# A change to a kernel

A Trainium2 kernel in raw Bass. Each change is traced through the code before it is run; then its result is given, and at the end why.

## The inputs

From the reference program:

~~~python
D_MODEL = 1024
BATCH = 1
SEQ = 256
DEPTH = 2
GRID_W = 64
CTX_LEN = 256
HEAD_DIM = 64
MLA_HEADS = D_MODEL // (2 * HEAD_DIM)
MLA_Q_RANK = 3 * D_MODEL // 8
MLA_KV_RANK = D_MODEL // 4
MLA_NOPE = HEAD_DIM
MLA_ROPE = HEAD_DIM // 2
MLA_QK = MLA_NOPE + MLA_ROPE
MLA_V = HEAD_DIM
NA_HEADS = D_MODEL // (2 * HEAD_DIM)
NA_WIN_ROWS = 8
NA_WIN_COLS = 16
D_IN = MLA_Q_RANK + MLA_KV_RANK + MLA_ROPE + 3 * NA_HEADS * HEAD_DIM
ROPE_THETA = 10000.0
Q_BLOCK = 128
CONV_WIDTH = 31
PEER_HEADS = 8
PEER_N_KEYS = 128
PEER_N_EXPERTS = PEER_N_KEYS * PEER_N_KEYS
PEER_TOPK = 16
PEER_KEY_DIM = 256
PEER_TOKEN_BLOCK = 128
EPS = 1e-6
CHUNK = 64
RMS_EPS = 1e-6
D_FF = 2816
DA_HEADS = 4
DA_HEAD_DIM = 64
DA_V_DIM = 2 * DA_HEAD_DIM
DA_WIDTH = DA_HEADS * DA_V_DIM
ML_HEADS = 4
ML_QK_DIM = 64
ML_V_DIM = 128
ML_WIDTH = ML_HEADS * ML_V_DIM
ML_CONV = 4
ML_QK_COLS = 2 * ML_HEADS * ML_QK_DIM
MIX_WIDTH = DA_WIDTH + ML_WIDTH
SPLIT_IDX = tuple(int(s) for s in np.cumsum(COLS)[:-1])
def setup_inputs(seed=0):
    out = dict(first_inputs(seed))
    for name, value in second_inputs(seed + 1).items():
        if name != "x":
            out[name + "_2"] = value
    return out
def setup_inputs(seed=0):
    import zlib
    import numpy as np
    out = dict(_drawn_inputs(seed))
    spreads = {}
    factors = {'g_norm1': 2.741,
     'mla_g_qa': 8.0,
     'mla_g_kva': 4.627,
     'mla_g_q': 8.0,
     'mla_g_k': 8.0,
     'na_g_q': 8.0,
     'na_g_k': 8.0,
     'na_rpb': 6.724,
     'conv_b_pw1': 18.234,
     'conv_b_ln': 8.297,
     'ml_conv_b_2': 7.95,
     'g_norm2': 3.027,
     'conv_b_dw': 8.0,
     'conv_g_ln': 2.979,
     'conv_b_pw2': 3.104}
    for name, (base, spread) in spreads.items():
        noise = np.random.default_rng([zlib.crc32(name.encode()), seed]).standard_normal(out[name].shape)
        drawn = base * np.exp(spread * noise) if base else spread * noise
        out[name] = jnp.asarray(drawn.astype(out[name].dtype))
    for name, factor in factors.items():
        out[name] = (out[name] * factor).astype(out[name].dtype)
    return out
~~~

## The kernel

This version passes the check below. Parts that the changes do not touch are left out, as marked.

~~~python
import itertools
import math
from collections import namedtuple
from contextlib import ExitStack
import numpy as np
import concourse.bass as bass
from concourse import mybir
F32 = mybir.dt.float32
F32R = mybir.dt.float32r
U32 = mybir.dt.uint32
ALU = mybir.AluOpType
ACT = mybir.ActivationFunctionType
AX_X = mybir.AxisListType.X
P = 128
D = 1024
KC = D // P
T = 256
TB = T // P
S2 = 2 * T
GRID_W = 64
H = 8
NOPE, ROPE = 64, 32
QK = NOPE + ROPE
WIN_COLS, WIN_ROWS = 16, 8
TAPS = 31
NKEY = 128
TOPK = 16
# ... lines 28 to 33 left out
LAYERS = 2
THETA = 10000.0
# ... lines 36 to 40 left out
HALF = D // 2
# ... lines 42 to 48 left out
WAVE = 32
WAVES = T // WAVE
GROUP_HEADS = P // WAVE
WAVE_GROUPS = H // GROUP_HEADS
# ... lines 53 to 66 stand in the diff
ADA_PARTS = [(0, 0, 4), (0, 4, 12), (1, 0, 4), (1, 4, 12)]
# ... lines 68 to 71 left out
ALL_PICKS = LAYERS * PICKS
# ... lines 73 to 76 left out
AHEAD = 4
# ... lines 78 to 80 left out
    at, out = 0, {}
# ... lines 82 to 92 left out
    at, out = 0, {}
# ... lines 94 to 158 left out
def gather_order():
    order = {"pe": {}, "act": {}, "dve": {}, "pool": {}}
    def put(what, *which, **beats):
        for engine, beat in beats.items():
            order[engine].setdefault(beat, []).append((what, *which))
    for m in range(2 * H):
        put("query", 0, 0, m, pe=-1, act=-1)
# ... lines 166 to 172 stand in the diff
    put("exps", 1, act=5)
# ... lines 174 to 180 left out
    for k in range(LATE_ROWS):
# ... lines 182 to 224 stand in the diff
        end = WAVE_PICKS * (v + 1)
        put("fold", v, act=end, pe=end + 1, dve=end + 2)
# ... lines 227 to 267 left out
        before, plan.bank_set = plan.bank_set, banks
# ... lines 269 to 318 left out
    for beat in range(FIRST_BEAT, END_BEAT):
# ... lines 320 to 375 left out
def bass_two_blocks(nc, stream, mod_rows_in, c_rows, x_cols, ctx_cols, cols_in, const_in, tab_attn, tab_mix, rpb_windows, keys_in, gain_rows,
# ... lines 377 to 380 left out
    with ExitStack() as ctx:
        def sb(name, shape, dt=F32):
            return ctx.enter_context(nc.sbuf_tensor(name, shape, dt))
        def sem(name):
            return ctx.enter_context(nc.semaphore(name))
        weights = sb("weights", [P, SLOTS, D])
# ... lines 387 to 393 stand in the diff
        a_hi = sb("a_hi", [P, KC, T], F32R)
# ... lines 395 to 399 left out
        mod = sb("mod", [P, LAYERS, 48, 2])
        gain = sb("gain", [P, 5, KC])
        cond = sb("cond", [P, KC, COL_WIDTH])
        mod_rows = sb("mod_rows", [P, 4, HALF])
        rstd = sb("rstd", [P, 2, T])
        small = sb("small", [P, 256])
        arena = sb("arena", [P, T * NKEY])
        ps = ctx.enter_context(nc.psum_tensor("ps", [P, 8, 512], F32))
# ... lines 408 to 413 stand in the diff
        def bank(pr):
            return ps[:, pr.bank, :]
        def y_tok(b):
            return ps[:, 2 * b:2 * b + 2, :].rearrange("p b n -> p (b n)")
        def col(name, k=0, n=1, rows=slice(0, P)):
            return cols[rows, COL[name][0] + k:COL[name][0] + k + n]
        def const(name, rows=slice(0, P), a=0, b=None):
            first, n = CON[name]
            return con[rows, first + a:first + (n if b is None else b)]
# ... lines 423 to 454 left out
                  for name in ("ctx", "pt") for e in range(2)]
# ... lines 456 to 465 stand in the diff
        score = R["s"].rearrange("p (r e k) -> p r e k", r=2, e=2)
        score2 = R["s2"].rearrange("p (e k) -> p e k", e=2)
        top_v = R["tv"].rearrange("p (e k) -> p e k", e=2)
        top_i = R["ti"].bitcast(U32).rearrange("p (e k) -> p e k", e=2)
        top_f = R["tf"].rearrange("p (e k) -> p e k", e=2)
        cand, cand2, best, best_p = R["cand"], R["cand2"], R["bv"], R["bp"].bitcast(U32)
        ab_u = R["ab"][:, 0:2 * TOPK].bitcast(U32).rearrange("p (e k) -> p e k", e=2)
        ab_f = R["ab"][:, 2 * TOPK:4 * TOPK].rearrange("p (e k) -> p e k", e=2)
# ... lines 474 to 482 stand in the diff
            r = k % PAIR_RING
            return arena_pairs[:, r, :] if r < ARENA_PAIRS else held_pairs[:, r - ARENA_PAIRS, :]
        def u_of(k):
# ... lines 486 to 491 stand in the diff
        padded = R["pad"].rearrange("p (c t) -> p c t", c=KC)
        tap_diags = R["taps"].rearrange("p (r n) -> p r n", r=TAP_DIAGS)
        acc = R["acc"].rearrange("p (c t) -> p c t", c=KC)
        squares = R["sqr"].rearrange("p (c t) -> p c t", c=KC)
        sig = R["sg"].rearrange("p (b t) -> p b t", b=2)
        pw_tmp = R["tmp"].rearrange("p (b t) -> p b t", b=2)
        M = carve([("z", 16 * T), ("vd", TB * 512), ("vl", TB * 512), ("tab", 6 * T), ("rt", 2 * 2 * T),
# ... lines 499 to 515 left out
        conv = M["cv"].rearrange("p (c t) -> p c t", c=4)
# ... lines 517 to 530 left out
        W_BASE, F_BASE = {}, {}
# ... lines 532 to 534 left out
        SPLIT_BASE, PART_BASE = {}, {}
# ... lines 536 to 559 left out
        dve_order = sem("dve_order")
# ... lines 561 to 565 left out
        late_landed = [sem(f"late_landed{r}") for r in range(2)]
# ... lines 567 to 572 stand in the diff
        late_added = sem("late_added")
# ... lines 574 to 585 left out
        logits_ready = sem("logits_ready")
# ... lines 587 to 589 left out
        expert_ready = sem("expert_ready")
# ... lines 591 to 597 stand in the diff
        gate_set = sem("gate_set")
        block_squared = sem("block_squared")
# ... lines 600 to 605 stand in the diff
        gated_ready = sem("gated_ready")
        taps_copied = sem("taps_copied")
        tap_done = sem("tap_done")
        centred = sem("centred")
        conv_act = sem("conv_act")
# ... lines 611 to 641 left out
        def wait_product(eng, pr, i=0, back=0):
            sems = tile_done if pr.on_tile else bank_ready
            eng.wait_ge(sems[pr.unit], pr.ready_per * i + (pr.ready - back * pr.ready_per))
        def wait_taken(eng, pr, i=0):
            eng.wait_ge(bank_taken[pr.bank], pr.use + pr.per * i)
# ... lines 647 to 655 left out
        def taken(ins, pr):
            ins.then_inc(bank_taken[pr.bank], 1)
# ... lines 658 to 663 stand in the diff
                     "conv0": GLU_COLS[0], "next0": OUT_COLS[0], "conv1": GLU_COLS[1], "next1": OUT_COLS[1]}
# ... lines 665 to 667 left out
        block_cols = [slice(P * b, P * (b + 1)) for b in range(TB)]
        def width(cols_of):
            return cols_of.stop - cols_of.start
# ... lines 671 to 776 left out
        def _(act):
# ... lines 778 to 821 left out
            def shift(key, dst, shift_col):
                for c in range(KC):
                    act.wait_ge(scaled_ready, FEEDS[key] - KC + c + 1)
                    act.activation(dst(c), dst(c), ACT.Identity, bias=shift_col(c)).then_inc(a_ready, 1)
# ... lines 826 to 988 left out
            def gather():
                pl = PL["gather", 0]
                def pick(k):
                    at = k % PICKS
                    one = slice(at, at + 1)
                    act.wait_ge(dot_done, k + 1)
# ... lines 995 to 1006 stand in the diff
                    pr = pl["query", l, b, m]
                    copy_product(pr, pq[:, m, part], bank(pr)[:, 0:width(part)])
                def scores(c):
# ... lines 1010 to 1018 left out
                def exps(c):
                    act.wait_ge(logits_ready, c + 1)
# ... lines 1021 to 1023 left out
                def new_keys(_):
# ... lines 1025 to 1037 stand in the diff
                        wait_product(act, pl["fold", v - 1])
                    act.activation(y_wave, ps[:, v % 2, :], ACT.Copy).then_inc(y_copied, 1)
                def conv_squares(b):
                    for v in range(WAVES // 2):
                        wait_taken(act, pl["fold", WAVES // 2 * b + v])
                    square_block(f"conv{b}")
                def conv_sum(b):
# ... lines 1045 to 1059 stand in the diff
                        if k >= TAP_DIAGS:
                            chunk, tap = divmod(k - TAP_DIAGS, TAPS)
                            if tap < TAPS - 1:
                                act.wait_ge(tap_used, (TAPS - 1) * chunk + tap + 1)
                            else:
                                wait_product(act, pl["taps", chunk // len(TAPPED), TAPPED[chunk % len(TAPPED)]])
                        act.activation(tap_diags[:, k % TAP_DIAGS, :], const("ident"), ACT.Copy,
                                       scale=col("w_dw", TAPS * c + j)).then_inc(tap_diag, 1)
                def tap_out(b, c):
                    pr = pl["taps", b, c]
                    n = width(OUT_COLS[b])
                    wait_product(act, pr)
# ... lines 1072 to 1087 stand in the diff
                def next_sum(b):
# ... lines 1089 to 1095 stand in the diff
                shift("first", lambda c: a_in[:, c, block_cols[0]], lambda c: mod[:, 0, 24 + c, 0:1])
# ... lines 1097 to 1103 stand in the diff
                        pick(beat)
# ... lines 1105 to 1290 left out
        def _(pe):
# ... lines 1292 to 1300 left out
            def linear(t, dst, rhs, i=0, start=True, chunks=None, a=0, b=P):
                loaded(t, i)
                for k in range(KC):
                    if chunks is not None:
                        pe.wait_ge(a_ready, chunks - KC + k + 1)
                    ins = pe.matmul(dst, wt(t, k, a, b), rhs(k), start=(k == 0), stop=(k == KC - 1))
                return ins
# ... lines 1308 to 1546 left out
            def last_matrices(pl, i, outs, counts, gated_before):
# ... lines 1548 to 1554 left out
                for n, o in enumerate(outs):
                    for half in range(2):
# ... lines 1557 to 1574 stand in the diff
                    claim(pr)
# ... lines 1576 to 1620 left out
                def block_sum(pr, key):
                    n = width(norm_cols[key])
                    pe.wait_ge(block_squared, BLOCK_SQUARED[key])
                    sum_squares(pr, lambda k: squares[:, k, 0:n], KC)
                def conv_sum(b):
# ... lines 1626 to 1634 stand in the diff
                    pr = pl["taps", b, c]
                    out_cols = OUT_COLS[b]
                    if part == 0:
                        pe.wait_ge(gated_ready, KC * b + PW1_ORDER.index(c) + 1)
                        claim(pr)
                    for j in range(part * TAP_PART, min(TAPS, (part + 1) * TAP_PART)):
# ... lines 1641 to 1646 left out
                            ins.then_inc(tap_used, 1)
# ... lines 1648 to 1661 stand in the diff
                    if m == 0:
                        pe.wait_ge(conv_act, KC * (b + 1))
                    claim(pr)
                    linear(t, bank(pr)[:, 0:width(OUT_COLS[b])], lambda k: a_in[:, k, OUT_COLS[b]]) \
                        .then_inc(tile_done[t.unit], 1)
                def next_sum(b):
                    block_sum(pl["next_sum", b], f"next{b}")
                steps = {"query": query, "scores": scores, "rows": rows, "late": late, "late_norm": late_norm,
# ... lines 1670 to 1677 stand in the diff
                    if b == TB - 1:
                        wait_taken(pe, pl["fold", ALL_WAVES - 1])
# ... lines 1680 to 1846 left out
        def _(dve):
            order = {"n": 0, "i": None, "per": 0}
            def link(ins):
                ins.then_inc(dve_order, 1)
                order["n"] += 1
                n = order["n"]
                dve.wait_ge(dve_order, n if order["i"] is None else order["i"] * order["per"] + n)
# ... lines 1854 to 1901 left out
            def inverse(key, pr):
                r = rstd[:, NORM_SLOT[key], norm_cols[key]]
                wait_taken(dve, pr)
                return r
# ... lines 1906 to 1967 left out
            def apply_norm(key, pr, src, g, dst, signal):
                r = inverse(key, pr)
                for c in range(KC):
                    dve.scalar_tensor_tensor(out=dst(c), in0=src(c), scalar=g(c), in1=r, op0=ALU.mult,
                                             op1=ALU.mult).then_inc(signal, 1)
            def attn():
# ... lines 1974 to 2063 left out
                for m, pr in enumerate(pl["out"]):
                    wait_product(dve, pr)
                    x = h_res[:, m, block_cols[0]]
                    taken(dve.scalar_tensor_tensor(out=x, in0=bank(pr)[:, 0:P], scalar=mod[:, 0, 16 + m, 0:1],
                                                   in1=x, op0=ALU.mult, op1=ALU.add), pr)
# ... lines 2069 to 2078 stand in the diff
                    link(ins)
                    for values, scratch, top, index in rows:
                        dve.max_index(index[:, 0:8], top[:, 0:8], values)
                    for values, scratch, top, index in rows:
                        ins = dve.match_replace(scratch, top[:, 0:8], values, LOWEST)
                    link(ins)
                    for values, scratch, top, index in rows:
                        ins = dve.max(top[:, 8:16], scratch)
                    link(ins)
# ... lines 2088 to 2117 stand in the diff
                                             op1=ALU.add).then_inc(expert_ready, 1)
                def settle(c):
                    at = c % GROUPS
                    part = gate[:, TOPK * at:TOPK * (at + 1)]
# ... lines 2122 to 2128 stand in the diff
                    if k % WAVE_PICKS == 0:
                        wait_taken(dve, pl["rows", v][1])
                    u = u_of(k)
                    dve.wait_ge(pair_landed[k % PAIR_RING], landed(k))
# ... lines 2133 to 2136 left out
                def late(m):
# ... lines 2138 to 2141 left out
                    dve.scalar_tensor_tensor(out=x, in0=bank(pr)[:, P * (m % 4):P * (m % 4 + 1)],
                                             scalar=mod[:, 0, 16 + m, 0:1], in1=x, op0=ALU.mult,
                                             op1=ALU.add).then_inc(late_added, 1)
                    if m % 4 == 3:
# ... lines 2146 to 2157 stand in the diff
                    dve.memset(padded[:, :, half + T:PAD], 0.0)
                def fold(v):
# ... lines 2160 to 2183 stand in the diff
                    dve.sem_inc(gated_ready, 1)
# ... lines 2185 to 2191 stand in the diff
                            w = col("w_dw", TAPS * c + j)
                            if j == 0:
                                ins = dve.tensor_scalar(to, x, w, col("b_dw", c), ALU.mult, ALU.add)
                            else:
                                dve.wait_ge(tap_done, tapped[0] - len(chunks) + 1)
# ... lines 2197 to 2200 left out
                def mean(b):
# ... lines 2202 to 2208 left out
                    dve.sem_inc(centred, 1)
# ... lines 2210 to 2233 stand in the diff
                for beat in range(FIRST_BEAT, END_BEAT):
# ... lines 2235 to 2468 left out
    part = w[:, P * m:P * (m + 1)]
# ... lines 2470 to 2485 left out
    at = [0]
    def put(tile):
        stream[at[0]] = tile
        at[0] += 1
# ... lines 2490 to 2500 left out
    for first in (672, 1184):
# ... lines 2502 to 2512 left out
        for beat in range(FIRST_BEAT, END_BEAT):
# ... lines 2514 to 2554 left out
    def put(name, v, k=0, row=0):
        a = COL[name][0] + k
        out[row:row + v.shape[0], a:a + v.shape[1]] = v
    feat = lambda v: v.reshape(-1, P).T
    one = lambda v: v.reshape(-1, 1)
# ... lines 2560 to 2586 left out
    def put(name, v, row=0):
        a = CON[name][0]
        con[row:row + v.shape[0], a:a + v.shape[1]] = v
# ... lines 2590 to 2608 left out
    row, column = (t // GRID_W).astype(np.float32), (t % GRID_W).astype(np.float32)
    inv = (1.0 / (THETA ** (np.arange(ROPE // 4, dtype=np.float32) / (ROPE // 4)))).astype(np.float32)
    ang = np.concatenate([row[:, None] * inv, column[:, None] * inv], axis=1).T
    tab_attn = np.zeros((P, 2 * T + TB * T), np.float32)
    for half in range(2):
# ... lines 2614 to 2616 left out
    first = np.clip(t % GRID_W - WIN_COLS // 2, 0, GRID_W - WIN_COLS)[:, None]
# ... lines 2618 to 2620 left out
    inv = (THETA ** (-np.arange(0, 64, 2, dtype=np.float32) / 64)).astype(np.float32)
# ... lines 2622 to 2668 left out
~~~

## The check

Each version is built for the chip and then run in the instruction-level simulator with its race detector on. The run must end, and the outputs must be finite and agree with the reference within bounds. A version can fail by a data race, a semaphore race, a deadlock, NaN or inf, wrong values, a read of memory that it has not written, or a refusal by the build. The simulator fills memory that was never written with NaN and refuses most reads of bytes that still belong to an earlier tile.

## Change 1, to the kernel above

~~~diff
--- before.py
+++ after.py
@@ -53,14 +53,21 @@
 GROUPS = WAVES * WAVE_GROUPS
 WAVE_PICKS = WAVE_GROUPS * TOPK
 PICKS = GROUPS * TOPK
-GLU_COLS = [slice(0, 128), slice(128, 256)]
-OUT_COLS = [slice(0, 96), slice(96, 256)]
+GLU_COLS = [slice(0, 160), slice(160, 256)]
+OUT_COLS = [slice(0, 128), slice(128, 256)]
 WIDEST = 160
-PW1_ORDER = [4, 0, 1, 5, 2, 3, 6, 7]
-TAPPED = [4, 5, 6, 7]
-DIRECT = [(0, 1), (2, 3)]
+PW1_ORDER = [3, 0, 1, 2, 4, 5, 6, 7]
+TAPPED = [3, 4, 5, 6, 7]
+DIRECT = [(0, 1, 2)]
 TAP_PART = 4
+DIRECT_PART = 1
 TAP_DIAGS = 8
+GLU_SET = "gelu"
+CONV_BEATS = (162, 258)
+GLU_STEP = 2
+DIRECT_BEATS = 31
+QUERY_STEP = (1, 2)
+LATE_GROUPS = {16: 8, 24: 8}
 ARENA_PAIRS = 6
 PAIR_RING = ARENA_PAIRS + 4
 DIAGS = 8
@@ -166,7 +173,8 @@
         if m % (2 * GROUP_HEADS) == 2 * GROUP_HEADS - 1:
             c = m // (2 * GROUP_HEADS)
             put("scores", c, pe=-1, act=-1)
-            put("choose", c, dve=c - 1)
+            for part in range(3):
+                put("choose", c, part, dve=c - 1)
             if c == 0:
                 put("rows", 0, pe=-1, act=-1)
     put("exps", 0, act=-1)
@@ -182,43 +190,46 @@
         put("late_row", k, pool=16 + 6 * k, dve=20 + 6 * k)
     put("late_mods", 0, dve=104)
     put("pad", 0, dve=106)
-    for b, base in enumerate((130, 258)):
-        put("conv_squares", b, act=base + 1)
-        put("conv_sum", b, pe=base + 2, act=base + 3, dve=base + 4)
-        put("conv_shift", b, act=base + 5)
+    for b, base in enumerate(CONV_BEATS):
+        put("conv_squares", b, act=base)
+        put("conv_sum", b, pe=base + 1, act=base + 1, dve=base + 2)
+        put("conv_shift", b, act=base + 3)
+        parts = -(-TAPS // TAP_PART)
+        glu = base + 4
         for i, c in enumerate(PW1_ORDER):
-            put("pw1", b, c, pe=base + 6 + 3 * i, act=base + 8 + 3 * i, dve=base + 9 + 3 * i)
-        for n, pair in enumerate(DIRECT):
-            first = base + (16, 25)[n]
-            for part in range(0, TAPS, TAP_PART):
-                put("direct", b, n, part, dve=first + part // TAP_PART)
-        parts = -(-TAPS // TAP_PART)
+            put("pw1", b, c, pe=glu + GLU_STEP * i, act=glu + GLU_STEP * i + 2, dve=glu + GLU_STEP * i + 3)
+        first_tap = glu + GLU_STEP * PW1_ORDER.index(TAPPED[0]) + 3
         for n, c in enumerate(TAPPED):
             for part in range(parts):
-                beat = base + 11 + parts * n + part
+                beat = first_tap + parts * n + part
                 put("diags", b, c, part, act=beat)
                 put("taps", b, c, part, pe=beat + 1)
-            put("tap_out", b, c, act=base + 11 + parts * (n + 1) + 1)
-        last = base + 12 + parts * len(TAPPED)
-        put("mean", b, pe=last + 1, dve=last + 2)
-        put("var", b, act=last + 3, pe=last + 4)
-        put("var_root", b, act=last + 5)
-        put("spread", b, dve=last + 6, act=last + 7)
+            put("tap_out", b, c, act=first_tap + parts * (n + 1) + 1)
+        for n, group in enumerate(DIRECT):
+            first = glu + GLU_STEP * max(PW1_ORDER.index(c) for c in group) + 3 + n * DIRECT_BEATS
+            for i, part in enumerate(range(0, TAPS, DIRECT_PART)):
+                put("direct", b, n, part, dve=first + i)
+        last = max(first + i, first_tap + parts * len(TAPPED) + 1)
+        put("mean", b, pe=last, dve=last + 1)
+        put("var", b, act=last + 2, pe=last + 2)
+        put("var_root", b, act=last + 3)
+        put("spread", b, dve=last + 4, act=last + 5)
         for m in range(KC):
-            put("pw2", b, m, pe=last + 8 + m, dve=last + 10 + m)
-        put("next_squares", b, act=last + 19)
-        put("next_sum", b, pe=last + 20, act=last + 21, dve=last + 22)
-        put("next_shift", b, act=last + 23)
+            put("pw2", b, m, pe=last + 6 + m, act=last + 7 + m, dve=last + 8 + m)
+        put("next_squares", b, act=last + 16)
+        put("next_sum", b, pe=last + 17, act=last + 17, dve=last + 18)
+        put("next_shift", b, act=last + 19)
         for m in range(2 * H):
-            beat = last + 24 + (2 * m if b == 0 else m if m < H else m + 2)
+            beat = last + 20 + QUERY_STEP[b] * m
             put("query", 1, b, m, pe=beat, act=beat + 1)
     put("new_keys", 0, act=222)
     for c in range(2, ALL_GROUPS):
         beat = TOPK * (c - 1)
-        late = 3 if c == GROUPS + WAVE_GROUPS * 3 else 0
+        late = LATE_GROUPS.get(c, 0)
         put("scores", c, pe=beat - 6 + late, act=beat - 4 + late)
-        put("choose", c, dve=beat + 1)
-        put("exps", c, act=beat + 6)
+        for part in range(3):
+            put("choose", c, part, dve=beat + 1 + max(late - 4, 0) + 2 * part)
+        put("exps", c, act=beat + 6 + max(late - 4, 0))
     for v in range(ALL_WAVES):
         if v:
             put("rows", v, pe=WAVE_PICKS * v - 12, act=WAVE_PICKS * v - 10)
@@ -387,7 +398,7 @@
         h_res = sb("h_res", [P, KC, T])
         sq = sb("sq", [P, KC * T])
         a_in = sq[:, :].rearrange("p (c t) -> p c t", c=KC)
-        with nc.sbuf_tensor("held", [P, KC, D], F32) as held:
+        with nc.sbuf_tensor("held", [P, KC, D], F32) as held, nc.sbuf_tensor("gated", [P, 2, TOPK, WAVE], F32) as gated:
             pass
         w_hi = sb("w_hi", [P, 2, D], F32R)
         w_lo = sb("w_lo", [P, 2, D], F32R)
@@ -408,6 +419,7 @@
         h_tok = h_res[:, :, :].rearrange("p c t -> p (c t)").rearrange("p (b n) -> p b n", b=TB)
         x_tok = sq[:, :].rearrange("p (b n) -> p b n", b=TB)
         row_root = sb("row_root", [P, 4, TB])
+        half_bias, pw2_bias = small[:, 224:224 + KC], small[:, 232:232 + KC]
         stat = sb("stat", [P, 3, 32])
         raw_max, neg_max, row_sum = stat[:, 0], stat[:, 1], stat[:, 2]
         da_stat = small[:, 0:8 * AHEAD].rearrange("p (b n) -> p b n", b=AHEAD)
@@ -456,10 +468,10 @@
         R = carve([("keys", 2 * H * NKEY), ("hb", 2 * D), ("q", 2 * H * T), ("s", 2 * 2 * NKEY), ("s2", 2 * NKEY),
                    ("tv", 2 * TOPK), ("ti", 2 * TOPK), ("tf", 2 * TOPK), ("cand", TOPK * TOPK), ("cand2", TOPK * TOPK),
                    ("bv", TOPK), ("bp", TOPK), ("ab", 4 * TOPK), ("eq", 2 * TOPK * TOPK), ("res", 2 * TOPK), ("inv", 1),
-                   ("idx", PICKS), ("gate", PICKS), ("raw", PICKS), ("act", PICKS), ("w", PICKS),
+                   ("idx", PICKS), ("gate", PICKS), ("raw", PICKS), ("act", PICKS), ("fold", 2 * HALF // 4),
                    ("diag", DIAGS * WAVE), ("y", HALF), ("uv", ARENA_PAIRS * 2 * D),
-                   ("pad", KC * (T + TAPS - 1)), ("acc", KC * WIDEST), ("sqr", KC * WIDEST), ("sg", 2 * P),
-                   ("tmp", 2 * WIDEST), ("taps", TAP_DIAGS * P), ("row", D)])
+                   ("pad", KC * (T + TAPS - 1)), ("acc", KC * P), ("sqr", KC * WIDEST), ("sg", 2 * WIDEST),
+                   ("tmp", 2 * P), ("taps", TAP_DIAGS * P), ("row", D)])
         sub_keys = R["keys"].rearrange("p (m n) -> p m n", m=2 * H)
         h_rows = R["hb"].rearrange("p (b n) -> p b n", b=2)
         pq = R["q"].rearrange("p (m t) -> p m t", m=2 * H)
@@ -474,9 +486,10 @@
         eq = R["eq"].rearrange("p (e k a) -> p e k a", e=2, k=TOPK)
         pick = R["res"].rearrange("p (e k) -> p e k", e=2)
         expert = R["idx"].bitcast(U32)
-        gate, act_raw, act_out, act_w = R["gate"], R["raw"], R["act"], R["w"]
+        gate, act_raw, act_out = R["gate"], R["raw"], R["act"]
         diag = R["diag"].rearrange("p (r n) -> p r n", r=DIAGS)
         y_wave = R["y"]
+        folded = R["fold"].rearrange("p (e c t) -> p e c t", e=2, c=4)
         arena_pairs = R["uv"].rearrange("p (r n) -> p r n", r=ARENA_PAIRS)
         held_pairs = held[:, :, :].rearrange("p r n -> p (r n)").rearrange("p (r n) -> p r n", r=PAIR_RING - ARENA_PAIRS)
         def pair_of(k):
@@ -486,6 +499,8 @@
             return pair_of(k)[:, 0:D]
         def v_of(k, a=0, b=D):
             return pair_of(k)[:, D + a:D + b]
+        def gated_token(k):
+            return gated[:, k // TOPK % 2, k % TOPK, :]
         act_ring = sq[:, 0:2 * T].rearrange("p (b t) -> p b t", b=2)
         v_full = sq[:, 2 * T:4 * T].rearrange("p (b t) -> p b t", b=2)
         PAD = T + TAPS - 1
@@ -567,6 +582,7 @@
         row_dot = sem("row_dot")
         squares_ready = sem("squares_ready")
         scaled_ready = sem("scaled_ready")
+        normed_ready = sem("normed_ready")
         a_ready = sem("a_ready")
         chunk_added = sem("chunk_added")
         chunk_squared = sem("chunk_squared")
@@ -591,7 +607,6 @@
         pair_landed = [sem(f"pair_landed{r}") for r in range(PAIR_RING)]
         dot_done = sem("dot_done")
         gelu_done = sem("gelu_done")
-        weighed = sem("weighed")
         diag_ready = sem("diag_ready")
         v_used = sem("v_used")
         y_copied = sem("y_copied")
@@ -600,6 +615,9 @@
         act_ready = sem("act_ready")
         w_ready = sem("w_ready")
         sig_ready = sem("sig_ready")
+        glu_tanh = sem("glu_tanh")
+        half_bias_ready = sem("half_bias_ready")
+        biases_ready = sem("biases_ready")
         conv_ready = sem("conv_ready")
         tap_diag = sem("tap_diag")
         tap_used = sem("tap_used")
@@ -658,6 +676,7 @@
         def landed(k):
             return 16 * (k // PAIR_RING + 1)
         NORM_KEYS = ["lat", "ctx", "first", "late", "conv0", "next0", "conv1", "next1"]
+        LATE_NORMS = NORM_KEYS[3:]
         NORM_SLOT = {"lat": 0, "ctx": 1, "first": 0, "late": 0, "conv0": 1, "next0": 0, "conv1": 1, "next1": 0}
         FEEDS = {k: 8 * (j + 1) for j, k in enumerate(NORM_KEYS)}
         norm_cols = {"lat": slice(0, T), "ctx": slice(0, T), "first": QUERY_COLS[0][0], "late": QUERY_COLS[0][1],
@@ -995,12 +1014,10 @@
                     act.activation(act_out[:, one], act_raw[:, one], ACT.Gelu).then_inc(gelu_done, 1)
                     if k % TOPK == 0:
                         act.wait_ge(gate_set, k // TOPK + 1)
-                    act.wait_ge(gelu_done, k + 1)
-                    act.activation(act_w[:, one], act_out[:, one], ACT.Copy, scale=gate[:, one]).then_inc(weighed, 1)
-                    act.wait_ge(weighed, k + 1)
                     if k >= DIAGS:
                         act.wait_ge(v_used, k - DIAGS + 1)
-                    act.activation(diag[:, k % DIAGS, :], const("token"), ACT.Copy, scale=act_w[:, one]) \
+                    act.wait_ge(gelu_done, k + 1)
+                    act.activation(diag[:, k % DIAGS, :], gated_token(k), ACT.Copy, scale=act_out[:, one]) \
                         .then_inc(diag_ready, 1)
                 def query(l, b, m):
                     part = QUERY_COLS[l][b]
@@ -1025,13 +1042,18 @@
                     last = pl["scores", GROUPS - 1]
                     wait_product(act, last)
                     act.dma_start(R["keys"], keys_in[1]).then_inc(keys_loaded, 16)
+                def gain_shift(key, g, shift_col):
+                    act.wait_ge(normed_ready, LATE_NORMS.index(key) + 1)
+                    for c in range(KC):
+                        x = a_in[:, c, norm_cols[key]]
+                        act.activation(x, x, ACT.Identity, bias=shift_col(c), scale=gain[:, g, c:c + 1]).then_inc(a_ready, 1)
                 def late_squares(_):
                     square_chunks("late", lambda c: act.wait_ge(late_added, c + 1))
                 def late_norm(_):
                     act.preload_act_table_set(ROOT_SET)
                     root(pl["late_norm", 0], "late")
                 def shift_late(_):
-                    shift("late", lambda c: a_in[:, c, block_cols[1]], lambda c: mod[:, 0, 24 + c, 0:1])
+                    gain_shift("late", 2, lambda c: mod[:, 0, 24 + c, 0:1])
                 def fold(v):
                     act.wait_ge(v_used, WAVE_PICKS * (v + 1))
                     if v:
@@ -1045,15 +1067,20 @@
                     act.preload_act_table_set(ROOT_SET)
                     root(pl["conv_sum", b], f"conv{b}")
                 def conv_shift(b):
-                    shift(f"conv{b}", lambda c: a_in[:, c, GLU_COLS[b]], lambda c: mod[:, 1, c, 0:1])
+                    gain_shift(f"conv{b}", 3, lambda c: mod[:, 1, c, 0:1])
                 def pw1(b, c):
                     n = KC * b + PW1_ORDER.index(c)
                     pr = pl["pw1", b, c]
                     wait_product(act, pr)
                     if n >= 2:
                         act.wait_ge(gated_ready, n - 1)
-                    act.activation(sig[:, n % 2, :], bank(pr)[:, P:2 * P], ACT.Sigmoid,
-                                   bias=col("b_pw1", 8 + c)).then_inc(sig_ready, 1)
+                    cols_of = GLU_COLS[b]
+                    t = sig[:, n % 2, 0:width(cols_of)]
+                    act.wait_ge(half_bias_ready, 1)
+                    act.activation(t, bank(pr)[:, width(cols_of):2 * width(cols_of)], ACT.Tanh, scale=0.5,
+                                   bias=half_bias[:, c:c + 1]).then_inc(glu_tanh, 1)
+                    act.wait_ge(glu_tanh, n + 1)
+                    act.activation(t, t, ACT.Copy, scale=0.5, bias=0.5).then_inc(sig_ready, 1)
                 def diags(b, c, part):
                     for j in range(part * TAP_PART, min(TAPS, (part + 1) * TAP_PART)):
                         k = TAPS * (len(TAPPED) * b + TAPPED.index(c)) + j
@@ -1072,16 +1099,26 @@
                     taken(act.activation(acc[:, c, 0:n], bank(pr)[:, 0:n], ACT.Identity, bias=col("b_dw", c)), pr)
                 def var(b):
                     n = width(OUT_COLS[b])
-                    act.wait_ge(centred, (KC + 2) * b + 1)
+                    act.wait_ge(centred, 3 * b + 1)
                     act.activation(squares[:, :, 0:n], acc[:, :, 0:n], ACT.Square).then_inc(centred, 1)
                 def var_root(b):
                     act.preload_act_table_set(ROOT_SET)
                     inverse_root(pl["var", b], rstd[:, 0, OUT_COLS[b]], D)
                 def spread(b):
+                    act.wait_ge(centred, 3 * b + 3)
                     for c in range(KC):
-                        act.wait_ge(centred, (KC + 2) * b + 3 + c)
                         act.activation(a_in[:, c, OUT_COLS[b]], acc[:, c, 0:width(OUT_COLS[b])], ACT.Silu,
-                                       bias=col("b_ln", c)).then_inc(conv_act, 1)
+                                       scale=col("g_ln", c), bias=col("b_ln", c)).then_inc(conv_act, 1)
+                def pw2(b, m):
+                    pr = pl["pw2", b, m]
+                    n = width(OUT_COLS[b])
+                    wait_product(act, pr)
+                    if b == 0 and m == 0:
+                        act.wait_ge(biases_ready, 1)
+                    if KC * b + m >= 2:
+                        act.wait_ge(chunk_added, KC * b + m - 1)
+                    taken(act.activation(pw_tmp[:, m % 2, 0:n], bank(pr)[:, 0:n], ACT.Identity,
+                                         scale=mod[:, 1, 16 + m, 0:1], bias=pw2_bias[:, m:m + 1]), pr)
                 def next_squares(b):
                     act.wait_ge(chunk_added, KC * (b + 1))
                     square_block(f"next{b}")
@@ -1089,7 +1126,7 @@
                     act.preload_act_table_set(ROOT_SET)
                     root(pl["next_sum", b], f"next{b}")
                 def next_shift(b):
-                    shift(f"next{b}", lambda c: a_in[:, c, OUT_COLS[b]], lambda c: mod[:, 1, 24 + c, 0:1])
+                    gain_shift(f"next{b}", 4, lambda c: mod[:, 1, 24 + c, 0:1])
                 square_chunks("first", lambda c: wait_taken(act, PL["attn"]["out"][c]))
                 act.dma_start(R["keys"], keys_in[0]).then_inc(keys_loaded, 16)
                 root(pl["norm"], "first")
@@ -1097,7 +1134,7 @@
                 steps = {"query": query, "scores": scores, "rows": rows, "exps": exps, "new_keys": new_keys,
                          "late_squares": late_squares, "late_norm": late_norm, "shift_late": shift_late, "fold": fold,
                          "conv_squares": conv_squares, "conv_sum": conv_sum, "conv_shift": conv_shift, "pw1": pw1,
-                         "diags": diags, "tap_out": tap_out, "var": var, "var_root": var_root, "spread": spread,
+                         "diags": diags, "tap_out": tap_out, "var": var, "pw2": pw2, "var_root": var_root, "spread": spread,
                          "next_squares": next_squares, "next_sum": next_sum, "next_shift": next_shift}
                 for beat in range(FIRST_BEAT, END_BEAT):
                     if 0 <= beat < ALL_PICKS:
@@ -1557,18 +1594,20 @@
                         y_rows_of(1, half, o, n, False).then_inc(part_used, 1)
             def gather():
                 pl = PL["gather", 0]
-                def pick(k):
+                def pick_pair(k):
                     v = k // WAVE_PICKS
                     if k % WAVE_PICKS == 0 and v >= 2:
                         pe.wait_ge(y_copied, v - 1)
-                    pe.wait_ge(diag_ready, k + 1)
-                    pe.wait_ge(pair_landed[k % PAIR_RING], landed(k))
-                    for half in range(2):
-                        first = WAVE * (2 * (k % 2) + half)
-                        ins = pe.matmul(ps[first:first + WAVE, v % 2, :], diag[:, k % DIAGS, :],
-                                        v_of(k, HALF * half, HALF * (half + 1)), start=(k % WAVE_PICKS < 2),
-                                        stop=(k % WAVE_PICKS >= WAVE_PICKS - 2), skip_group_check=True)
-                    ins.then_inc(v_used, 1)
+                    for one in (k, k + 1):
+                        pe.wait_ge(diag_ready, one + 1)
+                        pe.wait_ge(pair_landed[one % PAIR_RING], landed(one))
+                    for one in (k, k + 1):
+                        for half in range(2):
+                            first = WAVE * (2 * (one % 2) + half)
+                            ins = pe.matmul(ps[first:first + WAVE, v % 2, :], diag[:, one % DIAGS, :],
+                                            v_of(one, HALF * half, HALF * (half + 1)), start=(k % WAVE_PICKS == 0),
+                                            stop=(k % WAVE_PICKS == WAVE_PICKS - 2), skip_group_check=True)
+                        ins.then_inc(v_used, 1)
                 def query(l, b, m):
                     t, pr = pl["t", "query", l, b, m][0], pl["query", l, b, m]
                     part = QUERY_COLS[l][b]
@@ -1626,9 +1665,10 @@
                     block_sum(pl["conv_sum", b], f"conv{b}")
                 def pw1(b, c):
                     pr = pl["pw1", b, c]
+                    size = width(GLU_COLS[b])
                     claim(pr)
                     for e, t in enumerate(pl["t", "pw1", b, c]):
-                        linear(t, bank(pr)[:, P * e:P * (e + 1)], lambda k: a_in[:, k, GLU_COLS[b]],
+                        linear(t, bank(pr)[:, size * e:size * (e + 1)], lambda k: a_in[:, k, GLU_COLS[b]],
                                chunks=FEEDS[f"conv{b}"] if e == 0 and c == PW1_ORDER[0] else None) \
                             .then_inc(tile_done[t.unit], 1)
                 def taps(b, c, part):
@@ -1648,14 +1688,14 @@
                         else:
                             finish(ins, pr)
                 def mean(b):
-                    pe.wait_ge(tap_done, TAPS * 2 * len(DIRECT) * (b + 1))
+                    pe.wait_ge(tap_done, TAPS * sum(len(group) for group in DIRECT) * (b + 1))
                     for c in TAPPED:
                         wait_taken(pe, pl["taps", b, c])
                     n = width(OUT_COLS[b])
                     sum_squares(pl["mean", b], lambda k: acc[:, k, 0:n], KC)
                 def var(b):
                     n = width(OUT_COLS[b])
-                    pe.wait_ge(centred, (KC + 2) * b + 2)
+                    pe.wait_ge(centred, 3 * b + 2)
                     sum_squares(pl["var", b], lambda k: squares[:, k, 0:n], KC)
                 def pw2(b, m):
                     t, pr = pl["t", "pw2", b, m][0], pl["pw2", b, m]
@@ -1670,8 +1710,8 @@
                          "fold": fold, "conv_sum": conv_sum, "pw1": pw1, "taps": taps, "mean": mean, "var": var,
                          "pw2": pw2, "next_sum": next_sum}
                 for beat in range(FIRST_BEAT, END_BEAT):
-                    if 0 <= beat < ALL_PICKS:
-                        pick(beat)
+                    if 0 <= beat < ALL_PICKS and beat % 2:
+                        pick_pair(beat - 1)
                     for what, *which in ORDER["pe"].get(beat, ()):
                         steps[what](*which)
                 for b in range(TB):
@@ -2069,10 +2109,11 @@
                 wait_taken(dve, pl["out"][7])
             def gather():
                 pl = PL["gather", 0]
-                def normed(key, pr, l, g):
+                def normed(key, pr):
                     part = norm_cols[key]
-                    apply_norm(key, pr, lambda c: h_res[:, c, part], lambda c: gain[:, g, c:c + 1],
-                               lambda c: a_in[:, c, part], scaled_ready)
+                    dve.tensor_tensor(a_in[:, :, part], h_res[:, :, part],
+                                      inverse(key, pr).unsqueeze(1).to_broadcast([P, KC, width(part)]),
+                                      ALU.mult).then_inc(normed_ready, 1)
                 def top16(rows):
                     for values, scratch, top, index in rows:
                         ins = dve.max(top[:, 0:8], values)
@@ -2088,30 +2129,29 @@
                     for values, scratch, top, index in rows:
                         ins = dve.max_index(index[:, 8:16], top[:, 8:16], scratch)
                     link(ins)
-                def choose(c):
+                def choose(c, part):
                     at = c % GROUPS
-                    wait_taken(dve, pl["scores", c])
-                    top16([(score[:, c % 2, e, :], score2[:, e, :], top_v[:, e, :], top_i[:, e, :]) for e in range(2)])
-                    dve.tensor_copy(top_f, top_i)
-                    link(dve.tensor_tensor(cand.rearrange("p (i j) -> p i j", i=TOPK),
-                                           top_v[:, 0, :].unsqueeze(2).to_broadcast([P, TOPK, TOPK]),
-                                           top_v[:, 1, :].unsqueeze(1).to_broadcast([P, TOPK, TOPK]), ALU.add))
-                    top16([(cand, cand2, best, best_p)])
-                    part = gate[:, TOPK * at:TOPK * (at + 1)]
-                    dve.tensor_tensor(part, best, best[:, 0:1].to_broadcast([P, TOPK]),
-                                      ALU.subtract).then_inc(logits_ready, 1)
+                    if part == 0:
+                        wait_taken(dve, pl["scores", c])
+                        top16([(score[:, c % 2, e, :], score2[:, e, :], top_v[:, e, :], top_i[:, e, :]) for e in range(2)])
+                        return
+                    if part == 1:
+                        dve.tensor_copy(top_f, top_i)
+                        link(dve.tensor_tensor(cand.rearrange("p (i j) -> p i j", i=TOPK),
+                                               top_v[:, 0, :].unsqueeze(2).to_broadcast([P, TOPK, TOPK]),
+                                               top_v[:, 1, :].unsqueeze(1).to_broadcast([P, TOPK, TOPK]), ALU.add))
+                        top16([(cand, cand2, best, best_p)])
+                        dve.tensor_tensor(gate[:, TOPK * at:TOPK * (at + 1)], best, best[:, 0:1].to_broadcast([P, TOPK]),
+                                          ALU.subtract).then_inc(logits_ready, 1)
+                        return
                     dve.tensor_scalar(ab_u[:, 0], best_p, 4, None, ALU.logical_shift_right)
                     link(dve.tensor_scalar(ab_u[:, 1], best_p, 15, None, ALU.bitwise_and))
                     link(dve.tensor_copy(ab_f, ab_u))
-                    for e in range(2):
-                        ins = dve.tensor_tensor(eq[:, e], const("iota", a=0, b=TOPK).unsqueeze(1)
-                                                .to_broadcast([P, TOPK, TOPK]),
-                                                ab_f[:, e].unsqueeze(2).to_broadcast([P, TOPK, TOPK]), ALU.is_equal)
-                    link(ins)
-                    for e in range(2):
-                        ins = dve.tensor_tensor(eq[:, e], eq[:, e], top_f[:, e, :].unsqueeze(1)
-                                                .to_broadcast([P, TOPK, TOPK]), ALU.mult)
-                    link(ins)
+                    link(dve.tensor_tensor(eq.rearrange("p e k a -> p (e k) a"),
+                                           const("iota", a=0, b=TOPK).unsqueeze(1).to_broadcast([P, 2 * TOPK, TOPK]),
+                                           R["ab"][:, 2 * TOPK:4 * TOPK].unsqueeze(2).to_broadcast([P, 2 * TOPK, TOPK]),
+                                           ALU.is_equal))
+                    link(dve.tensor_tensor(eq, eq, top_f.unsqueeze(2).to_broadcast([P, 2, TOPK, TOPK]), ALU.mult))
                     link(dve.reduce_sum(pick, eq, AX_X))
                     dve.scalar_tensor_tensor(out=expert[:, TOPK * at:TOPK * (at + 1)], in0=pick[:, 0],
                                              scalar=float(NKEY), in1=pick[:, 1], op0=ALU.mult,
@@ -2122,7 +2162,11 @@
                     dve.wait_ge(gate_exp, c + 1)
                     link(dve.reduce_sum(R["inv"], part, AX_X))
                     link(dve.reciprocal(R["inv"], R["inv"]))
-                    dve.tensor_tensor(part, part, R["inv"].to_broadcast([P, TOPK]), ALU.mult).then_inc(gate_set, 1)
+                    if c >= 2:
+                        dve.wait_ge(diag_ready, TOPK * (c - 1))
+                    dve.scalar_tensor_tensor(out=gated[:, c % 2], in0=part.unsqueeze(2).to_broadcast([P, TOPK, WAVE]),
+                                             scalar=R["inv"], in1=const("token").unsqueeze(1).to_broadcast([P, TOPK, WAVE]),
+                                             op0=ALU.mult, op1=ALU.mult).then_inc(gate_set, 1)
                 def pick_dot(k):
                     at = k % PICKS
                     v = k // WAVE_PICKS
@@ -2146,12 +2190,14 @@
                         dve.wait_ge(late_added, m + 1)
                         dve.sem_inc(bank_taken[pr.bank], 1)
                 def late_norm(_):
-                    normed("late", pl["late_norm", 0], 0, 2)
+                    normed("late", pl["late_norm", 0])
                 def late_row(k):
                     row_dots(EARLY_ROWS + k, EARLY_ROWS + k + 1)
                 def late_mods(_):
                     ada_rows(2)
                     ada_rows(3)
+                    dve.tensor_scalar(half_bias, col("b_pw1", 8, 8), 0.5, None, ALU.mult).then_inc(half_bias_ready, 1)
+                    dve.tensor_tensor(pw2_bias, col("b_pw2", 0, 8), mod[:, 1, 16:24, 0], ALU.mult).then_inc(biases_ready, 1)
                 def pad(_):
                     half = TAPS // 2
                     dve.memset(padded[:, :, 0:half], 0.0)
@@ -2160,24 +2206,23 @@
                     l, wave = divmod(v, WAVES)
                     pr = pl["fold", v]
                     wait_product(dve, pr)
-                    for c in range(4):
-                        for half in range(2):
-                            x = h_res[:, 4 * half + c, WAVE * wave:WAVE * (wave + 1)]
-                            at = WAVE * (2 * c + half)
-                            ins = dve.scalar_tensor_tensor(out=x, in0=bank(pr)[:, at:at + WAVE],
-                                                           scalar=mod[:, l, 40 + 4 * half + c, 0:1], in1=x,
-                                                           op0=ALU.mult, op1=ALU.add)
-                    taken(ins, pr)
+                    tokens = slice(WAVE * wave, WAVE * (wave + 1))
+                    sums = bank(pr)[:, 0:2 * P].rearrange("p (c e t) -> p e c t", c=4, e=2)
+                    scale = mod[:, l, 40:48, 0].rearrange("p (e c) -> p e c", e=2).unsqueeze(3)
+                    link(dve.tensor_tensor(folded, sums, scale.to_broadcast([P, 2, 4, WAVE]), ALU.mult))
+                    x = h_res[:, :, tokens].rearrange("p (e c) t -> p e c t", e=2)
+                    taken(dve.tensor_tensor(x, x, folded, ALU.add), pr)
                     wait_taken(dve, pr)
                 def conv_sum(b):
-                    normed(f"conv{b}", pl["conv_sum", b], 1, 3)
+                    normed(f"conv{b}", pl["conv_sum", b])
                 def pw1(b, c):
                     n = KC * b + PW1_ORDER.index(c)
                     pr = pl["pw1", b, c]
+                    size = width(GLU_COLS[b])
                     first = TAPS // 2 + GLU_COLS[b].start
                     dve.wait_ge(sig_ready, n + 1)
-                    ins = dve.scalar_tensor_tensor(out=padded[:, c, first:first + P], in0=bank(pr)[:, 0:P],
-                                                   scalar=col("b_pw1", c), in1=sig[:, n % 2, :], op0=ALU.add,
+                    ins = dve.scalar_tensor_tensor(out=padded[:, c, first:first + size], in0=bank(pr)[:, 0:size],
+                                                   scalar=col("b_pw1", c), in1=sig[:, n % 2, 0:size], op0=ALU.add,
                                                    op1=ALU.mult)
                     taken(ins, pr)
                     wait_taken(dve, pr)
@@ -2185,7 +2230,7 @@
                 tapped = [0]
                 def direct(b, n, part):
                     chunks, out_cols = DIRECT[n], OUT_COLS[b]
-                    for j in range(part, min(TAPS, part + TAP_PART)):
+                    for j in range(part, min(TAPS, part + DIRECT_PART)):
                         for c in chunks:
                             x = padded[:, c, out_cols.start + j:out_cols.stop + j]
                             to = acc[:, c, 0:width(out_cols)]
@@ -2210,24 +2255,21 @@
                 def spread(b):
                     n = width(OUT_COLS[b])
                     wait_taken(dve, pl["var", b])
-                    for c in range(KC):
-                        dve.scalar_tensor_tensor(out=acc[:, c, 0:n], in0=acc[:, c, 0:n], scalar=col("g_ln", c),
-                                                 in1=rstd[:, 0, OUT_COLS[b]], op0=ALU.mult,
-                                                 op1=ALU.mult).then_inc(centred, 1)
+                    part = acc[:, :, 0:n]
+                    dve.tensor_tensor(part, part, rstd[:, 0, OUT_COLS[b]].unsqueeze(1).to_broadcast([P, KC, n]),
+                                      ALU.mult).then_inc(centred, 1)
                 def pw2(b, m):
                     n = width(OUT_COLS[b])
                     pr = pl["pw2", b, m]
                     tmp = pw_tmp[:, m % 2, 0:n]
-                    wait_product(dve, pr)
-                    taken(dve.tensor_scalar(tmp, bank(pr)[:, 0:n], col("b_pw2", m), mod[:, 1, 16 + m, 0:1], ALU.add,
-                                            ALU.mult), pr)
                     wait_taken(dve, pr)
                     x = h_res[:, m, OUT_COLS[b]]
                     dve.tensor_tensor(x, x, tmp, ALU.add).then_inc(chunk_added, 1)
                     dve.wait_ge(chunk_added, KC * b + m + 1)
                 def next_sum(b):
-                    normed(f"next{b}", pl["next_sum", b], 1, 4)
-                normed("first", pl["norm"], 0, 2)
+                    normed(f"next{b}", pl["next_sum", b])
+                apply_norm("first", pl["norm"], lambda c: h_res[:, c, block_cols[0]], lambda c: gain[:, 2, c:c + 1],
+                           lambda c: a_in[:, c, block_cols[0]], scaled_ready)
                 steps = {"choose": choose, "late": late, "late_norm": late_norm, "late_row": late_row,
                          "late_mods": late_mods, "pad": pad, "fold": fold, "conv_sum": conv_sum, "pw1": pw1,
                          "direct": direct, "mean": mean, "spread": spread, "pw2": pw2, "next_sum": next_sum}
~~~

### Trace

1. Hunks in order.
- Constants: `GLU_COLS` becomes 0:160 and 160:256, `OUT_COLS` 0:128 and 128:256. Chunk 3 moves to the tapped side, and beats become parameters.
- `gather_order`: `choose` in three parts. Conv bases are 162 and 258, with new beats for pw1, taps, direct, pw2 and query.
- SBUF: `gated` is allocated with `held`, and `half_bias`/`pw2_bias` sit in `small`. Arena: `w` is replaced by `fold`, and `acc`, `sg`, `tmp` are resized.
- Semaphores: `weighed` goes. `normed_ready`, `glu_tanh`, `half_bias_ready`, `biases_ready` come.
- ACT: pick scales `gated_token(k)`. Adds `gain_shift`, tanh-based GLU, `spread` with `g_ln`, and a new `pw2`.
- PE: `pick_pair`, pw1 width, and the mean/var counts.
- DVE: wide `normed`, split `choose`, `settle` writing `gated`, wide `fold`, wide `spread`, short `pw2`.

2. Arena total. PICKS is 16 groups times 16 = 256, in floats per partition.
- keys, hb, q: 8192. s and s2: 768. tv, ti, tf: 96. cand and cand2: 512. bv and bp: 32. ab 64, eq 512, res 32, inv 1.
- idx, gate, raw, act, fold: 5 times 256 = 1280. diag 256, y 512, uv 12288, pad 8*286 = 2288, acc 1024, sqr 1280, sg 320, tmp 256, taps 1024, row 1024.
- The sum is 31761, below T*NKEY = 32768. Widths fit: acc and tmp hold 128, sqr and sg hold 160.

3. `gated` is 2*16*32*4 = 4096 bytes after `held` (32 KiB), and both are released at `pass`. `w_hi`, `w_lo` and `a_hi` cover 24 KiB of the reused range. What covers 32 to 36 KiB is in left-out lines 395 to 399, so this cannot be settled.

4. Can `settle` overwrite `gated` too early? For c = 2 it waits `diag_ready` >= 16, so picks 0..15 have read slot 0. For c = 31 it waits 480, which covers group 29 in slot 1. The reader waits `gate_set` >= k//16+1 at k % 16 == 0. `R["inv"]` is linked before use as a scalar. Ordered both ways.

5. `pick_pair` for k = 0: both picks carry start, in partition starts 0, 32 and 64, 96. Each quadrant sees one start per wave, as with the old `k % 32 < 2`. k = 30 stops wave 0. Beat 511 is odd, so pair 510 is issued. ACT pick k waits `v_used` >= k-7, supplied by a pair containing k-8, at PE beat at most k-7, whose own needs end at pick k-7. There is no cycle: for k = 8 the pair 0,1 needs only diags 0 and 1.

6. pw1: 2*160*4 = 1280 bytes, within one 2 KiB bank. `sig` slot n%2 is guarded by `gated_ready` >= n-1. Tanh then Copy is separated by `glu_tanh` >= n+1, and 0.5*tanh(0.5z+0.5b)+0.5 is the sigmoid. `half_bias` is written at DVE beat 104 and waited for.

7. `centred` per block: mean 1, the ACT square 1, spread 1, so 3b+1, 3b+2, 3b+3 match. `tap_done` per block is 31*3 = 93, matching `sum(len(group))`. ACT `pw2`: `pw_tmp[m % 2]` is reused only after `chunk_added` >= 8b+m-1, and DVE reads it after `wait_taken`. The algebra s*y + s*b matches with `pw2_bias`.

8. `fold`: old column WAVE*(2c+half) equals layout (c e t). `folded` is [P,2,4,32] and is linked before the add. One PSUM input only, so legal. Is `folded` reused safely? The final `wait_taken` closes the add before the next fold.

9. `choose`: the merged `eq` product uses `top_f.unsqueeze(2)`, written in part 1 after part 0's links. The `ab_f` copy is linked. Same arithmetic as before.

10. Block 0 beats: pw1 from 166, taps from 169 with last = 210, pw2 on PE from 216, queries 230..245. Scores 16 on PE at 242 need m 0..7, done by 237. Block 1 queries run 326..356, before scores 24 at 370. No inversion shows here.

11. Which tokens does conv0 need now? `GLU_COLS[0]` is 0:160, which is waves 0..4. Fold v puts act=32(v+1), pe=+1, dve=+2, so fold 4 writes `h_res[:, :, 128:160]` at DVE beat 162. ACT `conv_squares(0)` is also at beat 162. Its unchanged lines are `for v in range(WAVES // 2): wait_taken(act, pl["fold", WAVES // 2 * b + v])`, which for b = 0 waits on folds 0, 1, 2, 3. The old columns 0:128 needed exactly those. The new columns 128..159 need fold 4, and no printed wait names it.

12. Does something else order it? ACT's own `fold(4)` at beat 160 copies y out of PSUM, upstream of the DVE write. ACT `pick(162)` waits `dot_done` >= 163. That would cover fold 4 only if DVE ran its beat steps before `pick_dot(162)`; ACT and PE run the pick first, and the DVE loop body is left out. With the same order on DVE, dot 162 precedes fold 4, and the last link is missing. PE's sum waits on ACT's squares. DVE's `normed` follows fold 4's closing `wait_taken` on its own engine, so only the ACT read is exposed. The body of `square_block` is left out too; its call passes only the key.

13. Block 1 check: `GLU_COLS[1]` 160:256 needs folds 5..7, and the waits cover 4..7. That half is closed.

14. Weighing: ACT squares `h_res[:, :, 128:160]` while DVE's fold 4 adds into the same bytes, with waits only through fold 3. The engines run independently unless a semaphore orders them, and fold 4 also sits behind a PE stage. The likely first failure is an unordered read against write, ahead of any wrong rstd. The remaining doubts are the hidden DVE loop order and the overlay of `gated`. Forecast: a data race on `h_res`.

Verdict before the run: it fails with a data race (chance of passing: 21 in 100).

### Result

The version failed with a data race.

~~~text
RaceCondition: Single-core race (core 0)
WRITE(h_res) without proper synchronization with prior op READ(h_res) which is Activation instruction #627, but this WRITE is only synchronized with Activation instructions through #624.
Prior Instruction I-3771 : ACT Activation wait:S[bank_taken2]>=14 out=[dt.float32@arena_set+27857:[[32768, 128], [1, 1280]]] in=[dt.float32@h_res_set:[[2048, 128], [256, 8], [1, 160]], 0, 1, 0] func=ActivationFunctionType.Square  update:S[block_squared]++1
Current Instruction I-20366 : DVE TensorTensor wait:S[dve_order]>=254 out=[dt.float32@h_res_set+128:[[2048, 128], [256, 8], [1, 32]]] in=[dt.float32@h_res_set+128:[[2048, 128], [256, 8], [1, 32]], dt.float32@arena_set+11233:[[32768, 128], [1, 256]]] op=AluOpType.add  update:S[bank_taken2]++1
~~~

## Trying a fix

Steps 11 and 14 found it. Activation I-3771 is `square_block("conv0")`, reading 160 columns of `h_res`; DVE I-20366 is the add of `fold(4)` at offset 128, width 32. The repair derives the awaited folds from `GLU_COLS`: 0 to 4, then 5 to 7.

~~~diff
--- before.py
+++ after.py
@@ -1061,6 +1061,6 @@
                     act.activation(y_wave, ps[:, v % 2, :], ACT.Copy).then_inc(y_copied, 1)
                 def conv_squares(b):
-                    for v in range(WAVES // 2):
-                        wait_taken(act, pl["fold", WAVES // 2 * b + v])
+                    for v in range(GLU_COLS[b].start // WAVE, GLU_COLS[b].stop // WAVE):
+                        wait_taken(act, pl["fold", v])
                     square_block(f"conv{b}")
                 def conv_sum(b):
~~~

The squares of columns 128 to 159 now follow the add of fold 4. The new wait stands at ACT beat 162; fold 4 needs ACT only through beat 161 and PE through beat 161, and DVE reaches it before `conv_sum` at beat 164, so no cycle shows. No space changes. The run stopped near the first convolution, so a later fault in the new convolution, `spread` or second-layer steps may still be hidden, which is the main doubt. Chance of passing: 80 in 100.

The patched version passed the check.

The run confirms that with ACT waiting for folds 0 to 4 the race is gone and that no later fault was hidden in the simulated program; the patched version was not run on a chip. It cures the fault. The overlap of block 0's square with fold 4 is given up, which the data forbids; ACT instructions queued behind the wait now also follow fold 4. Block 1 no longer names fold 4, but ACT has already waited for it in block 0.

## Why change 1 failed

The rule is in the Trainium skill's architecture overview: engines run in parallel, and unsynchronized access to the same memory is a real hazard. Planned beats fix each engine's program order and are not semaphores. Before the change, block 0 ended at column 128, exactly where fold 3 ends.

On a chip. A chip could be harmed: squares taken before fold 4 give a root for columns 128 to 159 that does not match the folded values `normed` multiplies (not run).

The trace in hindsight. The forecast was right. Step 11 decided it: columns 128 to 159 need fold 4 "and no printed wait names it".

Step 12 rested on the left-out DVE loop body and the body of `square_block`; the message settles that nothing ordered the pair. Step 3 left open which buffers overlay `gated`. The patched version keeps that layout and passes, which settles it for the simulator only.

To carry over. When the bounds of a column block change over data that arrives in waves, recompute from the new bounds which waves each reader must be ordered after, readers on the writer's own engine included. A planned beat that puts the reader late gives no order between engines.
